# A change to a kernel

A Trainium2 kernel in raw Bass. Each change is traced through the code before it is run; then its result is given, and at the end why.

## The inputs

From the reference program:

~~~python
D_MODEL = 1024
BATCH = 1
SEQ = 512
DEPTH = 1
N_GROUPS = 4
GROUP_WIDTH = D_MODEL // N_GROUPS
HEAD_DIM = 64
GROUP_HEADS = GROUP_WIDTH // HEAD_DIM
CONV_CH = GROUP_WIDTH
CONV_WIDTH = 3
NSA_HEADS = GROUP_HEADS
CMP_LEN = 32
CMP_STRIDE = 16
SLC_LEN = 64
N_SLC = 16
WINDOW = 512
CMP_HIDDEN = GROUP_WIDTH
MLA_HEADS = GROUP_HEADS
Q_LORA = 3 * GROUP_WIDTH // 4
KV_LORA = GROUP_WIDTH // 2
NOPE_DIM = HEAD_DIM
ROPE_DIM = HEAD_DIM // 2
V_DIM = HEAD_DIM
ROPE_THETA = 10000.0
SB_HEADS = GROUP_HEADS
N_BUCKETS = 32
MAX_DISTANCE = 128
D_FF = 4 * D_MODEL
Q_BLOCK = 128
EPS = 1e-6
A_SIZES = [CONV_CH] * 3
NSA_SIZES = [NSA_HEADS * HEAD_DIM] + [HEAD_DIM] * 6 + [3 * NSA_HEADS]
MLA_SIZES = [Q_LORA, KV_LORA, ROPE_DIM]
SB_SIZES = [SB_HEADS * HEAD_DIM] * 3
IN_SIZES = A_SIZES + NSA_SIZES + MLA_SIZES + SB_SIZES
IN_COLS = sum(IN_SIZES)
f32 = jnp.float32
RET_HEADS = 4
RET_DK = 128
RET_DV = 256
RET_CHUNK = 128
GLA_HEADS = 4
GLA_DK = 128
GLA_DV = 256
GLA_RANK = 16
def setup_inputs(seed=0):
    out = dict(first_inputs(seed))
    for name, value in second_inputs(seed + 1).items():
        if name != "x":
            out[name + "_2"] = value
    return out
def setup_inputs(seed=0):
    import zlib
    import numpy as np
    out = dict(_drawn_inputs(seed))
    spreads = {}
    factors = {'conv_b': 3.803,
     'nsa_q_norm': 7.627,
     'nsa_k_norm': 7.966,
     'mla_q_a_norm': 5.567,
     'mla_kv_norm': 3.912,
     'mla_q_norm': 6.123,
     'mla_k_norm': 5.59,
     'norm2_w': 2.71,
     'ret_norm_w_2': 28.0,
     'ret_norm_b_2': 64.0,
     'gla_b_alpha_2': 13.322,
     'gla_norm_w_2': 27.656,
     'attn_sinks_2': 45.512,
     'rel_bias': 3.444,
     'out_norm_w': 3.502,
     'norm_mix_pre_2': 4.314,
     'norm_mix_post_2': 8.0,
     'norm_ffn_pre_2': 7.184,
     'norm_ffn_post_2': 8.0}
    for name, (base, spread) in spreads.items():
        noise = np.random.default_rng([zlib.crc32(name.encode()), seed]).standard_normal(out[name].shape)
        drawn = base * np.exp(spread * noise) if base else spread * noise
        out[name] = __import__('jax').numpy.asarray(drawn.astype(out[name].dtype))
    for name, factor in factors.items():
        out[name] = (out[name] * factor).astype(out[name].dtype)
    return out
~~~

## The kernel

This version passes the check below. Parts that the changes do not touch are left out, as marked.

~~~python
from contextlib import ExitStack
import numpy as np
import concourse.bass as bass
from concourse import mybir
ALU = mybir.AluOpType
ACT = mybir.ActivationFunctionType
F32 = mybir.dt.float32
F32R = mybir.dt.float32r
AX = mybir.AxisListType.X
P = 128
T = 512
N_TAB = 2 * T
# ... lines 13 to 21 left out
HD = 64
N_BUCKETS = 32
QKD = 96
F1 = 4 * D // P
PARTS1 = (6, 12, 14)
MOST1, LAST1 = max(PARTS1), len(PARTS1) - 1
F2 = 2816 // P
# ... lines 29 to 34 stand in the diff
N_ST = NT - 1
RAW = 3
N_ALONE = PARTS1[0]
SPL = 3
PCOL = {}
def _columns():
    at = 0
    for name, n in (("norm1", 8), ("conv_w", 6), ("conv_b", 2), ("nsa_q", 1), ("nsa_k", 2), ("mla_qa", 2),
# ... lines 43 to 45 left out
        PCOL[name] = at
        at += n
    return at
NPCOL = _columns()
SWA_SLOPE = np.exp2(-8.0 * np.arange(1, 17) / 16)
SWA_HEAD = [[(2 * (c // 4) + hf) * 4 + c % 4 for hf in range(2)] for c in range(8)]
IN_PARTS = ("cq", "n2", "pre", "fpre") + tuple(("ret", h) for h in range(1, 4)) + tuple(("gla", h) for h in range(4))
def plan():
# ... lines 54 to 120 left out
    part, ends = together(("kvc", "ksw"))
# ... lines 122 to 175 left out
    part, ends = together([("up1", 0, 0)])
    run([("use_h", "n2"), part(0, KD), ("norm", "n2"), ("st_norm", "n2")] + ends)
    for step in [step for step in order if step[0] == "sb_scores"]:
        at = order.index(step)
# ... lines 180 to 184 left out
    def behind(step, moved):
        for m in moved:
            order.remove(m)
        at = order.index(step) + 1
# ... lines 189 to 221 left out
    part, ends = together([("rq", 0)])
# ... lines 223 to 240 left out
    for h in range(4):
        nxt = (("gq", h + 1), ("gk", h + 1)) if h < 3 else (("gate", 1, 0), ("wq", 0))
# ... lines 243 to 251 left out
        if h < 3:
            put(("gla_scale", h + 1))
        put(("gla_out", h))
    put(("gla_split", 3))
# ... lines 256 to 262 stand in the diff
    for i in range(rounds):
        here = filler[len(filler) * i // rounds:len(filler) * (i + 1) // rounds]
        if i >= 2:
            order.append(("swa_pv",) + groups[i - 2])
        if i < len(groups):
# ... lines 268 to 283 left out
    at = order.index(("swa_turn", 7, 1)) + 1
# ... lines 285 to 297 left out
    part, end = together([("fg", 0, 2)])
# ... lines 299 to 331 left out
RING, BEHIND = {}, {}
def place_weights():
    on, at = [(0, None)] * (2 * SPL), 0
    for n, i in enumerate(SPLIT):
# ... lines 336 to 339 left out
        for m, unit in enumerate(units):
            at = (at + at % size) % (2 * SPL)
# ... lines 342 to 346 left out
            at = (at + size) % (2 * SPL)
# ... lines 348 to 356 left out
        elif not paired and RAW in free:
# ... lines 358 to 384 left out
LAST_MLA = max(n for n, step in enumerate(ORDER) if step[0] == "att_scores" and step[1][0][0] == "mla")
for n, step in enumerate(ORDER):
# ... lines 387 to 392 left out
FIRST_LOADS = 2
U_WEIGHT = {"n1": "norm1", "n2": "norm2", "pre_u": "pre", "fpre": "fpre"}
SEMAPHORES = """x_in0 x_in1 x_in2 x_in3 x_back ones_set r_cols mask_in mixer_in kv_in ksw_in kr_in kr_turn kr_again mla_w zeros table_out const_in wqb_in misc_in late_in alibi_in alibi_s bias_in y_out
w_hi wa_hi w_lo slot_used v_chain s_chain sq_s sq_v rstd rstd_used
# ... lines 397 to 403 stand in the diff
        self.at = {}
        self.n = {}
        self.sem = {}
    def did(self, name, *key, by=1):
        self.n[name] = self.n.get(name, 0) + by
        assert (name, key) not in self.at, (name, key)
        self.at[(name, key)] = self.n[name]
        return self.sem[name], by
    def after(self, name, *key):
        v = self.at.get((name, key)) or self.known.get((name, key))
# ... lines 414 to 419 left out
def _program(ctx, nc, a, known):
    C = Counts(known)
    did, after = C.did, C.after
    for name in SEMAPHORES:
        C.sem[name] = ctx.enter_context(nc.semaphore(name))
# ... lines 425 to 431 left out
    def sb(name, shape, dt=F32):
        return ctx.enter_context(nc.sbuf_tensor(name, shape, dt))
    bank = [ctx.enter_context(nc.psum_tensor(f"bank{b}", [P, 512], F32)) for b in range(8)]
    with nc.sbuf_tensor("t3_lo", [P, KD, T], F32R) as t3_lo:
        pass
    x_sb = sb("x_sb", [P, KD, T])
# ... lines 438 to 447 left out
    with nc.sbuf_tensor("sq_parts", [P, 3, T], F32R) as sq_r:
# ... lines 449 to 456 left out
    with nc.sbuf_tensor("ret_a_lo", [P, 1280], F32R) as ret_a_lo:
        pass
    with nc.sbuf_tensor("ret_a_v", [P, 1280], F32) as ret_a_v:
# ... lines 460 to 463 left out
    def sa(name, shape, dt=F32):
        return area.enter_context(nc.sbuf_tensor(name, shape, dt))
# ... lines 466 to 474 left out
    def se(name, shape, dt=F32):
        return early.enter_context(nc.sbuf_tensor(name, shape, dt))
# ... lines 477 to 486 left out
    part = ExitStack()
    def sp_(name, shape, dt=F32):
        return part.enter_context(nc.sbuf_tensor(name, shape, dt))
# ... lines 490 to 497 left out
    def sm_(name, shape, dt=F32):
        return mla_first.enter_context(nc.sbuf_tensor(name, shape, dt))
# ... lines 500 to 511 left out
    def sn(name, shape, dt=F32):
        return nsa.enter_context(nc.sbuf_tensor(name, shape, dt))
# ... lines 514 to 547 left out
    def ret_parts(what, dt):
        with ExitStack() as s:
            return [s.enter_context(nc.sbuf_tensor(n + what, [P, k, T], dt)) for n, k in (("qf_", 2), ("kf_", 2), ("vt_", NT))]
# ... lines 551 to 557 left out
    def si(name, shape, dt=F32):
        return inner.enter_context(nc.sbuf_tensor(name, shape, dt))
# ... lines 560 to 565 left out
    def sg(name, shape, dt=F32):
        return fp.enter_context(nc.sbuf_tensor(name, shape, dt))
    decay = sg("decay", [P, 4, T])
    ret_a_hi = sg("ret_a_t", [P, 1280], F32R)
    ret_o = (mix_o, att_pt)
    fp.close()
    ga_t = sg("ga_t", [P, T], F32R)
    wa_hl = sg("wa_hl", [P, T], F32R)
    gscan = sg("gscan", [P, T])
    gmask = sg("gmask", [P, P])
    gk_i = sg("gk_i", [P, T])
    g_st = sg("g_st", [P, N_ST, 256])
    g_qs = sg("g_qs", [P, T])
    ga_tok = sg("ga_tok", [P, NT, 3 * GA], F32R)
    wa2 = gk_i
    fp.close()
    g_ln, g_b, g_eb, g_ed = att_l[:, 0], att_l[:, 1], att_l[:, 2], att_l[:, 3]
    g_x = g_ln
    tiles_of = lambda t: t.rearrange("p (m i) -> p m i", i=P)
# ... lines 585 to 594 stand in the diff
    inner.close()
    m_hl = [si("m_hi", [P, KD, T], F32R), si("m_lo", [P, KD, T], F32R)]
    w_extra = si("w_extra", [P, 2, 1024], F32R)
    inner.close()
    mixers.close()
    mixers.enter_context(nc.sbuf_tensor("up to w_late", [P, KD, T], F32))
    w_late = mixers.enter_context(nc.sbuf_tensor("w_late", [P, 2, 1024], F32R))
    mixers.close()
    w_hi, w_lo = [[t[:, r] for r in range(SPL)] + [w_extra[:, n], w_fourth[:, n], w_late[:, n]] for n, t in enumerate(w_ring)]
    f_acc = merged
    N_PE = 4
    hid2 = [si("hid2_hi", [P, MOST2, T], F32R), si("hid2_lo", [P, MOST2, T], F32R)]
    sig2, sig_g = si("sig2", [P, 2, T]), si("sig_g", [P, 2, T])
    x_t = si("x_t", [P, 10, T], F32R)
    w_more2 = si("w_more2", [P, 1024])
# ... lines 610 to 613 left out
    LEFT, RIGHT = halves_t
# ... lines 615 to 627 left out
    def quarter(name, m):
        at = RING[(name, m)]
        half = slice(at % 2 * 512, at % 2 * 512 + 512)
        return w_ring[0][:, at // 2, half], w_ring[1][:, at // 2, half]
# ... lines 632 to 636 left out
    in_rows = lambda t: t.rearrange("p a (b n) -> p (a b) n", b=2)
    t_units = [in_rows(t[:, 2 * n:2 * n + 2]) for t, k in ((u2_lo05, 3), (x_t, 5)) for n in range(k)]
    t_hl = {"n2": [[in_rows(t[:, 2 * n:2 * n + 2]) for n in range(4)] for t in (h_hi, h_lo)],
            "h3": [[in_rows(m_hl[1][:, 2 * n:2 * n + 2]) for n in range(4)],
                   [in_rows(t3_lo[:, 2 * n + 2:2 * n + 4]) for n in range(3)] + [w_extra[:, 0].rearrange("p (k n) -> p k n", k=4)]],
            "fpre": [t_units[0:4], t_units[4:8]]}
# ... lines 643 to 649 stand in the diff
    last_gates = [p for p in PAIR_LIST if p[0] == "pair3"][-1]
    u2_t, q_t, p6_t = [tmp[:, n // 2, halves_t[n % 2]] for n in range(3)]
    def x_quarter(key, k, which):
        if which in (T1, T2, T3, T4):
# ... lines 654 to 664 left out
    def pair_low(n, c):
        return after("hid_d" if by_vector(n, c) else "hid_p", n, c)
# ... lines 667 to 689 left out
    def full(name):
        b, _, k = tenants[name]
        return C.sem[f"bank_full{b}"], k + 1
# ... lines 693 to 695 left out
    def release(name):
        return C.sem[f"bank_free{tenants[name][0]}"], 1
    def ps(name):
        return bank[tenants[name][0]]
# ... lines 700 to 732 left out
    EPS_COL = {"eps": 0, "eps*64": 1, "eps*96": 2, "gn_eps": 3}
# ... lines 734 to 750 left out
        if key in UNNORMED:
            return r_h[0:parts, 0:cols]
        return rstd_t[0:(P if key[0] == "mk" else parts), ring_at[key] % 3, 0:cols]
    def h_free(eng, key):
        last = None
# ... lines 756 to 762 left out
        if last in PAIR_LIST:
            eng.wait_ge(*after("st_pe", last, 6))
# ... lines 765 to 773 left out
    def att(u):
        kind = u[0]
        if kind in ("slc", "win"):
            _, h, qt = u
            pb = HD * (h % 2)
# ... lines 779 to 781 left out
            return dict(q=nq[pb:pb + HD, h // 2, qt * P:(qt + 1) * P], k=k[pb:pb + HD, 0:(qt + 1) * P],
# ... lines 783 to 786 left out
                        bank_last=(kind == "win" and h % 2 == 1 and qt == NT - 1),
                        gate=gates[:, qt, g:g + 1])
        if kind == "mla":
            _, h, qt = u
            return dict(q=mq[:, h, qt * P:(qt + 1) * P], k=mk[:, h, 0:(qt + 1) * P], w=(qt + 1) * P,
                        factor=q_factor[:, qt, h:h + 1],
                        bias=causal[:, (NT - 1 - qt) * P:T],
                        v=[mv[:, kt, h * HD:(h + 1) * HD] for kt in range(qt + 1)],
                        out=("mla_o", h // 2), pb=HD * (h % 2), qt=qt, first=True, last=True,
                        bank_first=(h % 2 == 0 and qt == 0), bank_last=(h % 2 == 1 and qt == NT - 1), gate=None)
    def ret_qk(name):
        n = name[1] % 2
        return [t[:, n] for t in ((qf_hi, qf_lo, qf_v) if name[0] == "rq" else (kf_hi, kf_lo, kf_v))]
    def qk_ready(name):
        return after("qk_lo", name) if name in FROM_U else evacuated(name)
    def ret_tile(t, jt):
        return t[:, SB_OFF[jt]:SB_OFF[jt] + T - jt * P]
# ... lines 804 to 811 stand in the diff
        return att_l[:, 2 * (g % 2) + r // 2, r % 2 * 256:r % 2 * 256 + 256]
    def swa_small(what, g):
        return swa_t[:, what, 4 * g:4 * g + 4].rearrange("p (f j) -> p f j", f=2)
    SWA_MAX, SWA_NEG, SWA_SINK, SWA_SUM, SWA_DEN, SWA_INV = range(6)
# ... lines 816 to 820 left out
    att_at = {u: i for i, u in enumerate(att_order)}
    ATT_RING = 6
    def att_row(u):
# ... lines 824 to 826 left out
        return (x_sb if u[0] == "mla" else tmp)[:, r - 4], par[:, NPCOL + 4 * (r - 4):NPCOL + 4 * (r - 4) + 4]
# ... lines 828 to 833 left out
    SB_OFF = [0, 512, 896, 1152]
# ... lines 835 to 837 left out
    def _(pe):
# ... lines 839 to 848 left out
        def fill(name, ins, keep=False):
            b = tenants[name][0]
            ins.then_inc(C.sem[f"bank_full{b}"], 1)
            n_full[b] += 1
            if not keep:
                filled.append(b)
# ... lines 855 to 860 left out
        def mm(out, lhs, rhs, start, stop, **kw):
            return pe.matmul(out, lhs, rhs, start=start, stop=stop, **kw)
# ... lines 863 to 876 left out
        def down_halves(nm, nk, i0):
# ... lines 878 to 880 left out
            def rows(hf, k0, k1):
# ... lines 882 to 905 left out
        def ms(key, n_src):
# ... lines 907 to 927 left out
            if key[0] == "mq":
                for t in range(NT):
                    last = mm(out[:, t:t + 1], rhs[:, t * P:(t + 1) * P], one[0:parts, 0:1], True, True,
                              skip_group_check=True)
                fill(("ms", key), last)
                return
            rows = P if key[0] == "mk" else parts
# ... lines 935 to 942 left out
        for step in ORDER:
            stage = step[0]
            if stage == "bias_tables":
                pe.wait_ge(C.sem["misc_in"], 16 * N_MISC)
                pe.wait_ge(*after("bcast_v"))
                for n, (c0, p0) in enumerate(TAB):
                    rows = slice(p0, p0 + N_BUCKETS + 1)
# ... lines 950 to 953 left out
            elif stage == "out_end":
# ... lines 955 to 958 left out
                outs = [take(name + (hf,))[:, 0:T // 2] for hf in range(2)]
                sums = [take(("ms", "post", hf))[:, 0:T // 2] for hf in range(2)]
                def rows(hf, k0, k1):
# ... lines 962 to 982 left out
            elif stage == "r_cols":
# ... lines 984 to 987 left out
                for t in range(NT):
                    last = mm(out[:, t:t + 1], r_h[:, t * P:(t + 1) * P], ident[:, 0:1], True, True,
                              skip_group_check=True)
# ... lines 991 to 995 left out
            elif stage == "fmk":
# ... lines 997 to 1002 left out
                if only in (["left"], ["right"]):
                    hf = only == ["right"]
                    side, tail = halves_t[hf], (0,) * (1 - hf)
                    for k in range(k0, k1):
                        wsl = slice(k * P, (k + 1) * P)
                        pe.wait_ge(*after("u_hi", seen_h, k, *tail))
                        for name in names:
                            i = SLOTS[name][0]
                            o = ps(name)[:, side]
                            mm(o, w_hi[RING[i]][:, wsl], xh[k][:, side], k == 0 and not hf, False,
                               skip_group_check=True)
# ... lines 1014 to 1170 left out
            elif stage == "cmp_turn_h":
                pe.wait_ge(*after("cmp_v", "i"))
                out = take("cmp_h")
                for kv in range(2):
                    pe.wait_ge(*evacuated(("cmp_u", kv)))
                    for c in range(2):
                        last = mm(out[:, (2 * kv + c) * 32:(2 * kv + c + 1) * 32], cmp_t[:, kv, c * P:(c + 1) * P], cmp_i[:],
                                  True, True, skip_group_check=True)
# ... lines 1179 to 1191 left out
            elif stage == "cmp_bias":
# ... lines 1193 to 1196 left out
                for qt in range(NT):
                    last = mm(out[:, qt * n:(qt + 1) * n], cb_t[:, qt * P:(qt + 1) * P], flip4, True, True,
                              skip_group_check=True)
                fill("cmp_bias", last)
            elif stage == "cmp_scores":
# ... lines 1202 to 1205 left out
                for qt in range(NT):
                    for j in range(2):
                        for hf in range(2):
                            pb = HD * hf
                            last = mm(ps(("cmp_sc", hf))[:, (qt * 2 + j) * N_CMP:(qt * 2 + j + 1) * N_CMP],
                                      nq[pb:pb + HD, j, qt * P:(qt + 1) * P], cmp_k[pb:pb + HD, 1, 0:N_CMP],
                                      True, True, skip_group_check=True)
# ... lines 1213 to 1220 left out
            elif stage == "att_scores":
# ... lines 1222 to 1229 left out
                for u in step[1]:
                    A = att(u)
                    fill(("sc", u), mm(ps(("sc", u))[:, 0:A["w"]], A["q"], A["k"], True, True))
            elif stage == "att_turn":
                for u in step[1]:
                    A = att(u)
# ... lines 1236 to 1240 left out
            elif stage == "att_pv":
# ... lines 1242 to 1245 left out
                outs = [ps(A["out"])[A["pb"]:A["pb"] + HD, A["qt"] * P:(A["qt"] + 1) * P] for _, A in units]
# ... lines 1247 to 1253 left out
                for u, A in units:
                    pe.wait_ge(*evacuated(("pt", u)))
                n = len(units[0][1]["v"])
                for b in range(n):
                    for (u, A), out in zip(units, outs):
                        last = mm(out, A["v"][b], att_pt[:, att_at[u] % 2, b * P:(b + 1) * P],
                                  A["first"] and b == 0, A["last"] and b == n - 1)
                        if b == n - 1:
                            if A["bank_last"]:
                                fill(A["out"], last)
                            else:
                                last.then_inc(*did("att_done", u))
            elif stage == "swa_scores":
                _, c, g = step
                pe.wait_ge(*evacuated(("wk", 1)))
# ... lines 1269 to 1279 stand in the diff
                for j in range(2):
                    out = take(("swa_pt", c, g, j))
                    for hf in range(2):
                        row = swa_row(c, g, hf, j)
                        for b in range(swa(c, hf, 2 * g + j)["w"] // P):
# ... lines 1285 to 1287 left out
            elif stage == "swa_pv":
# ... lines 1289 to 1292 left out
                for j in range(2):
                    pe.wait_ge(*evacuated(("swa_pt", c, g, j)))
                    qt = 2 * g + j
                    sides = [swa(c, hf, qt) for hf in range(2)]
# ... lines 1297 to 1305 left out
            elif stage == "mla_v":
                pe.wait_ge(*after("rstd_used", "ckv"))
                pe.wait_ge(C.sem["wqb_in"], 16 * N_MLA)
                for n in range(2):
                    out = take(("mv", n))
                    for t in range(2):
                        tt = 2 * n + t
                        last = mm(out[:, t * 256:(t + 1) * 256], ckv[:, tt * P:(tt + 1) * P], wvb[:], True, True,
                                  skip_group_check=True)
# ... lines 1315 to 1323 left out
            elif stage == "sb_scores":
# ... lines 1325 to 1327 left out
                for h in (2 * pair, 2 * pair + 1):
                    pb = HD * (h % 2)
# ... lines 1330 to 1332 left out
                for h in (2 * pair, 2 * pair + 1):
                    fill(("z", h, kt), mm(ps(("z", h, kt))[:, 0:P], ident_r[:], sbm_r[:, 2], False, False,
                                          skip_group_check=True), keep=True)
            elif stage == "sb_exp":
                _, pair, kt = step
                w = T - kt * P
                for h in (2 * pair, 2 * pair + 1):
                    out = take_over(("r", h, kt), ("z", h, kt))
                    for j in range(NT - 1, kt, -1):
                        for half in (sb_hi, sb_lo):
                            mm(out[:, (j - kt) * P:w], sbm_r[:, 1], half[:, h % 2, SB_OFF[j]:SB_OFF[j] + T - j * P],
                               False, False, skip_group_check=True)
                    pe.wait_ge(*after("sb_lo", h, kt))
                    for half in (sb_hi, sb_lo):
                        last = mm(out[:, 0:w], sbm_r[:, 0], half[:, h % 2, SB_OFF[kt]:SB_OFF[kt] + w], False,
                                  half is sb_lo, skip_group_check=True)
                    fill(("r", h, kt), last)
            elif stage == "sb_pv":
# ... lines 1351 to 1354 left out
                for kt in range(NT):
                    w = T - kt * P
                    for h in (2 * pair, 2 * pair + 1):
                        pb = HD * (h % 2)
# ... lines 1359 to 1361 left out
            elif stage == "ret_scores":
# ... lines 1363 to 1367 left out
                ks = slice(jt * P, (jt + 1) * P)
                fill(("rs", h, jt), mm3(out[:, 0:T - jt * P], kh[:, ks], kl[:, ks], qh[:, jt * P:T], ql[:, jt * P:T],
                                        True, True))
            elif stage == "ret_pv":
                h = step[1]
                pe.wait_ge(*evacuated((("rv", h // 2), NT - 1)))
                pe.wait_ge(*after("ra_lo", h, NT - 1))
# ... lines 1375 to 1426 left out
                        fill(("last", c), mm(ps(("last", c))[:, 0:T // 2], ident[:], f_acc[:, c, halves_t[1]], False, True))
            elif stage == "gla_chunks":
                h = step[1]
                pe.wait_ge(*evacuated(("ga_s", h)))
                for e in range(2):
                    out = take(("gla_o", h, e))
                    for m in range(NT):
# ... lines 1434 to 1436 left out
                        if m:
                            pe.wait_ge(*evacuated(("kv", h, m - 1)))
                            last = mm(out[:, ms_], g_st[:, m - 1, e * P:(e + 1) * P], g_qs[:, ms_], False, True,
                                      skip_group_check=True)
                    fill(("gla_o", h, e), last)
    @block.scalar
    def _(act):
# ... lines 1444 to 1452 left out
        act.activation(w_hi[0][:, 512:1024], w_raw[:, 0, 512:1024], ACT.Copy).then_inc(*did("first_hi"))
# ... lines 1454 to 1458 left out
        def copy_out(name, dst, src_ap, scale=1.0):
            act.wait_ge(*full(name))
            act.activation(dst, src_ap, ACT.Copy, scale=scale).then_inc(*release(name))
# ... lines 1462 to 1471 left out
        def square(key, c):
            srcs, parts, cols, one, scale, eps, waits = norms[key]
# ... lines 1474 to 1490 left out
        def last_half_square(hf):
# ... lines 1492 to 1494 left out
            act.activation(f_acc[:, KD - 1, halves_t[hf]], ps(last_f + (hf,))[:, 0:T // 2], ACT.Copy).then_inc(*did("last_c", hf))
# ... lines 1496 to 1504 left out
        def post_rstd(hf):
            r_half = rstd("post")[:, halves_t[hf]]
            act.wait_ge(*full(("ms", "post", hf)))
            act.activation(r_half, ps(("ms", "post", hf))[:, 0:T // 2], ACT.Ln, scale=norms["post"][4],
                           bias=small[:, EPS_COL["eps"], 6:7]).then_inc(*release(("ms", "post", hf)))
            act.wait_ge(*evacuated(("ms", "post", hf)))
            act.activation(r_half, r_half, ACT.Exp, scale=-0.5).then_inc(*did("rstd", "post", hf))
        def norm(key):
            srcs, parts, cols, one, scale, eps, waits = norms[key]
# ... lines 1514 to 1522 left out
            if key == "fpost":
                act.wait_ge(*after("rstd_used", ring_order[ring_at[key] - 3]))
                for hf in range(2):
# ... lines 1526 to 1528 left out
                    act.activation(r_half, total, ACT.Ln, scale=scale,
                                   bias=small[:, EPS_COL[eps], 6:7]).then_inc(*did("last_r", hf))
                    act.wait_ge(*after("last_r", hf))
                    act.activation(total, r_half, ACT.Exp, scale=-0.5).then_inc(*did("rstd", key, hf))
# ... lines 1533 to 1536 left out
            if key[0] == "mq":
                factor = q_factor[:, :, key[1]]
                act.activation(factor, ps(("ms", key))[:, 0:NT], ACT.Ln, scale=scale,
                               bias=small[:, EPS_COL[eps], 6:7]).then_inc(*release(("ms", key)))
                act.wait_ge(*evacuated(("ms", key)))
                act.activation(factor, factor, ACT.Exp, scale=-0.5).then_inc(*did("rstd", key))
                return
            rows = P if key[0] == "mk" else parts
# ... lines 1545 to 1550 left out
            act.activation(rstd(key), ps(("ms", key))[0:rows, 0:cols], ACT.Ln, scale=scale,
                           bias=small[0:rows, e, 6:7]).then_inc(*release(("ms", key)))
            act.wait_ge(*evacuated(("ms", key)))
            act.activation(rstd(key), rstd(key), ACT.Exp, scale=-0.5).then_inc(*did("rstd", key))
        def ready(name, c=None):
# ... lines 1556 to 1562 stand in the diff
            act.wait_ge(*after("st_s", name, {1: 2, 2: 4, 3: 3, 4: 4}[s]))
            act.wait_ge(*slot_done[BEHIND[(name, m)]])
            act.activation(quarter(name, m)[0], s_of(name, s), ACT.Copy).then_inc(*did("st_hi", name, m))
        def raw_hi(name, m):
            b = SLOTS[name][0]
# ... lines 1568 to 1570 left out
            act.activation(quarter(name, m)[0], raw(i)[:, c0:c0 + 512], ACT.Copy).then_inc(*did("wq_hi", name, m))
        def slots_hi(*slots):
            for i in slots:
                act.wait_ge(*landed(i))
                act.wait_ge(*slot_done[BEHIND[i]])
                act.activation(w_hi[RING[i]], raw(i), ACT.Copy).then_inc(*did("wa_hi", i))
        def pair_c11(name):
            r1_free(act, name, 0)
            act.wait_ge(*after("st_pe", name, Q_W12))
            act.activation(r1[:, 0, LEFT], ps((name, "a"))[:, 0:T // 2], ACT.Relu).then_inc(*release((name, "a")))
        def pair_left(name):
# ... lines 1582 to 1585 left out
            act.activation(hid1[0][:, name[2]], r1[:, 0], ACT.Copy).then_inc(*did("hid_s", ("up1", name[1], name[2])))
# ... lines 1587 to 1592 left out
        def pair_p6(name):
            old = pair_before(name)
            if old is not None:
                act.wait_ge(*after("st_u2", old))
            act.wait_ge(*after("st_pe", name, Q_S2))
            act.activation(p6_t, ps((name, "b"))[:, 0:T // 2], ACT.Copy).then_inc(*release((name, "b")))
        def gate_left(name):
            gate_free(act, name)
            act.wait_ge(*after("st_pe", name, Q_W12))
            act.activation(gate_rows(name)[1][:, LEFT], ps((name, "a"))[:, 0:T // 2], ACT.Sigmoid).then_inc(*did("sg", name, 0))
        def gate_right(name):
            g, s, u = gate_rows(name)
            act.wait_ge(*evacuated((name, "c")))
            act.activation(s[:, RIGHT], g[:, RIGHT], ACT.Sigmoid).then_inc(*did("sg", name, 1))
        def gate_high(name):
            act.wait_ge(*after("prod2", name))
            act.activation(hid2[0][:, name[2]], gate_rows(name)[0], ACT.Copy).then_inc(*did("hid_s2", name))
        def last_gate(name):
            act.wait_ge(*after("prod_d2", name, "gate"))
            act.activation(pair_half(name, "c"), gate_rows(name)[0][:, RIGHT], ACT.Sigmoid).then_inc(*did("sg", name, 1))
            for b, side in (("c", RIGHT), ("d", LEFT)):
                act.wait_ge(*after("prod_d2", name, b))
                act.activation(hid2[0][:, name[2], side], pair_half(name, b), ACT.Copy).then_inc(*did("hid_s2", name, b))
        def gates_left(name):
            act.wait_ge(*after("o_ready", 2, KD - 1))
            act.wait_ge(*after("st_pe", name, Q_W12))
            act.activation(gate3[:, name[2], LEFT], ps((name, "a"))[:, 0:T // 2], ACT.Sigmoid).then_inc(*release((name, "a")))
        def gates_right(name):
            act.wait_ge(*evacuated((name, "c")))
            g = gate3[:, name[2], RIGHT]
            act.activation(g, g, ACT.Sigmoid).then_inc(*did("sg", name, 0))
        def gates_second(name):
            act.wait_ge(*evacuated((name, "d")))
            g = gate3[:, name[2] + 1]
            act.activation(g, g, ACT.Sigmoid).then_inc(*did("sg", name, 1))
        def gates_phase(pairs):
# ... lines 1629 to 1647 left out
            act.wait_ge(*after("st_pe", pairs[-1], Q_W22))
            act.dma_start(x_sb[:, 2:KD], a["park"][:, 2:KD]).then_inc(C.sem["x_park"], 16)
            gates_second(pairs[-1])
        def pair_phase(pairs):
# ... lines 1652 to 1654 left out
            up = pairs[0][0] == "pair"
# ... lines 1656 to 1690 left out
        for step in ORDER:
            stage = step[0]
            if stage == "st_norm":
# ... lines 1694 to 1696 left out
                act.activation(r_bank[key][0][:], r_h[:], ACT.Copy).then_inc(*did("st_r", key))
            elif stage == "t3_split":
                act.wait_ge(*after("swa_n", 7, 1))
                for t in (T2, T1, T3, T4):
                    act.wait_ge(*after("st_t", "h3", t))
                    act.activation(t_hl["h3"][0][t], t_sum["h3"][t], ACT.Copy).then_inc(*did("st_xhi", "h3", ("t", t)))
            elif stage in ("st_split", "st_all"):
                key = step[1]
                for t in (T1, T2, T3, T4):
                    if stage == "st_all":
                        slots_hi(*{T1: ACT_HI[0:1], T3: ACT_HI[1:2]}.get(t, ()))
                    act.wait_ge(*after("st_t", key, t))
                    act.activation(t_hl[key][0][t], t_sum[key][t], ACT.Copy).then_inc(*did("st_xhi", key, ("t", t)))
                if stage == "st_all":
                    slots_hi(ACT_HI[2])
            elif stage == "st_x":
# ... lines 1713 to 1715 left out
                for n, (c0, side) in enumerate((X11, X21, X22)):
                    act.activation(x_hi[:, c0:c0 + 4, side], h_norm[key][:, c0:c0 + 4, side], ACT.Copy)\
                       .then_inc(*did("st_xhi", key, n))
# ... lines 1719 to 1729 left out
            elif stage == "sq_parts":
                key = step[1]
                act.wait_ge(*after("sq_v", key, len(norms[key][0]) - 1))
                act.activation(sum_high(key), sq_sum[:], ACT.Copy).then_inc(*did("sq_hi", key))
# ... lines 1734 to 1737 left out
            elif stage == "apply_h":
                for c in range(KD):
                    act.wait_ge(*(after("rstd_used", step[1]) if c == KD - 1 else after("h_t", step[1], c)))
                    act.activation(h_hi[:, c], tmp[:, c % 2], ACT.Copy).then_inc(*did("h_hi", step[1], c))
# ... lines 1742 to 1763 left out
            elif stage == "fm":
                name = step[1]
                key = name[0] if isinstance(name, tuple) else name
                if key == "up1":
# ... lines 1768 to 1771 left out
                    act.activation(hid1[0][:, c], r1[:, n % 2], ACT.Copy).then_inc(*did("hid_s", name))
                elif name in FROM_U:
                    hi, lo, v = ret_qk(name)
                    act.wait_ge(*evacuated(name))
                    act.activation(hi, v, ACT.Copy).then_inc(*did("qk_hi", name))
                elif key in ("rq", "rk"):
# ... lines 1778 to 1780 left out
                    act.activation(ret_qk(name)[0], ps(name)[:], ACT.Copy).then_inc(*did("qk_hi", name))
# ... lines 1782 to 1786 left out
                elif key == "gk":
                    copy_out(name, kf[:, name[1] % 2], ps(name)[:])
# ... lines 1789 to 1798 left out
                    n = sig_at[name]
                    act.wait_ge(*full(name))
                    act.wait_ge(*evacuated(sig_user(n - 2)))
                    functions("sigmoid")
                    act.activation(sig[:, n % 2], ps(name)[:], ACT.Sigmoid).then_inc(*release(name))
# ... lines 1804 to 1810 stand in the diff
                    act.dma_start(kv_raw[0:HD, 1], att_l[HD:P, 0]).then_inc(C.sem["kv_in"], 16)
# ... lines 1812 to 1819 stand in the diff
                    if n >= 2:
                        act.wait_ge(*evacuated(("fu", 0, n - 2)))
                    functions("sigmoid")
                    act.activation(sig_g[:, n % 2], sig2[:, n % 2], ACT.Sigmoid).then_inc(*did("gate_s", name))
            elif stage == "tm":
                _, _, name, _, s, ns = step
                if s < ns - 1:
                    continue
                if name[0] == "rv":
                    act.wait_ge(*full((("down1", LAST1, KD - 1), ("ret_o", 1, 1))[name[1]]))
                    for t in range(NT):
                        act.wait_ge(*after("rv_m", name, t))
                        for g in range(2):
                            gs = slice(g * 256, (g + 1) * 256)
                            ins = act.activation(vt_hi[:, t, gs], ps((name, t))[:, gs], ACT.Identity, bias=v_mean[:, t, g:g + 1])
                        ins.then_inc(*did("rv_hi", name, t))
# ... lines 1836 to 1838 left out
                for t in range(NT):
# ... lines 1840 to 1843 left out
                    elif name == "wv":
                        if t == 0:
                            act.wait_ge(C.sem["x_park"], 16 * N_PARK)
# ... lines 1847 to 1849 left out
                        act.activation(wv[:, t], ps((name, t))[:, 0:256], ACT.Copy).then_inc(*did("ga_hi", t))
                    else:
                        copy_out((name, t), vt[:, t], ps((name, t))[:])
                if name == "v1":
                    act.wait_ge(*evacuated(("v1", NT - 1)))
                    act.activation(gates, v1[:, :, 384:396], ACT.Exp, scale=-1.0).then_inc(*did("cmp_s", "g"))
# ... lines 1856 to 1879 left out
            elif stage == "cmp_turn":
# ... lines 1881 to 1884 left out
                act.activation(sbm_r[:], sbm[:], ACT.Copy).then_inc(*did("sb_r"))
            elif stage == "att_scores":
                functions("exp_ln")
                for u in step[1]:
                    A = att(u)
# ... lines 1890 to 1897 left out
                    else:
                        act.activation(L, L, ACT.Exp, bias=sm[:, 1:2], accum_out=sm[:, 2:3]).then_inc(*did("att_exp", u))
            elif stage == "att_turn":
                for u in step[1]:
                    A = att(u)
# ... lines 1903 to 1909 left out
            elif stage == "att_pv":
                for u in step[1]:
                    A = att(u)
# ... lines 1913 to 1915 left out
            elif stage == "swa_scores":
                _, c, g = step
                if (c, g) == (0, 0):
                    act.wait_ge(C.sem["alibi_in"], 16)
# ... lines 1920 to 2029 left out
                    act.activation(x_sb[:, c, halves_t[1]], ps(("last", c))[:, 0:T // 2], ACT.Copy).then_inc(*did("last_x", c))
# ... lines 2031 to 2042 left out
    def _(dve):
        def chain(ins):
            ins.then_inc(C.sem["v_chain"], 1)
            C.n["v_chain"] = C.n.get("v_chain", 0) + 1
            dve.wait_ge(C.sem["v_chain"], C.n["v_chain"])
        def own(name, *key):
            dve.wait_ge(*after(name, *key))
        def split(t, hi, lo, *event):
            chain(dve.tensor_copy(hi, t))
            dve.tensor_tensor(lo, t, hi.bitcast(F32), ALU.subtract).then_inc(*did(*event))
            own(*event)
# ... lines 2054 to 2067 left out
        def scaled(key, dst, src, w, parts=P):
# ... lines 2069 to 2111 left out
            dve.tensor_tensor(lo, s_of(name, s), hi.bitcast(F32), ALU.subtract).then_inc(*did("st_lo", name, m))
# ... lines 2113 to 2132 left out
        def pair_c12(name, last=False):
# ... lines 2134 to 2178 left out
                    dve.wait_ge(C.sem["x_park"], 16 * N_PARK)
                chain(dve.tensor_tensor(to, a_hi, b_hi, ALU.subtract))
                chain(dve.tensor_tensor(to, to, a_lo, ALU.add))
                dve.tensor_tensor(to, to, b_lo, ALU.subtract).then_inc(*did("st_t", "h3", t))
# ... lines 2183 to 2185 left out
                chain(dve.tensor_tensor(to, a_hi, t_sum["h3"][first], ALU.subtract))
                dve.tensor_tensor(to, to, a_lo, ALU.add).then_inc(*did("st_t", "h3", t))
        def pair_phase(pairs):
# ... lines 2189 to 2227 left out
            for b, side in (("c", RIGHT), ("d", LEFT)):
                own("prod_d2", last, b)
                own("hid_s2", last, b)
                hi, lo = [h[:, last[2], side] for h in hid2]
# ... lines 2232 to 2239 left out
            dve.tensor_tensor(t_sum[key][t], a, b, ALU.subtract).then_inc(*did("st_t", key, t))
        def t_low(key, t):
            own("st_xhi", key, ("t", t))
            hi, lo = t_hl[key][0][t], t_hl[key][1][t]
            dve.tensor_tensor(lo, t_sum[key][t], hi.bitcast(F32), ALU.subtract).then_inc(*did("st_xlo", key, ("t", t)))
# ... lines 2245 to 2270 left out
        for step in ORDER:
# ... lines 2272 to 2299 left out
            elif stage == "t3_split":
                for t in (T2, T1, T3, T4):
                    own("st_xhi", "h3", ("t", t))
                    dve.tensor_tensor(t_hl["h3"][1][t], t_sum["h3"][t], t_hl["h3"][0][t].bitcast(F32), ALU.subtract)\
                       .then_inc(*did("st_xlo", "h3", ("t", t)))
# ... lines 2305 to 2333 left out
            elif stage == "u_half":
# ... lines 2335 to 2339 left out
                dve.scalar_tensor_tensor(out=u_of[key][1][c][:, side], in0=norms[key][0][c][:, side],
                                         scalar=col(U_WEIGHT[key], c), in1=u_of[key][0][c].bitcast(F32)[:, side],
                                         op0=ALU.mult, op1=ALU.subtract).then_inc(*did("h_ready", key, c, *tail))
# ... lines 2343 to 2381 left out
            elif stage == "fm":
# ... lines 2383 to 2404 left out
                    dve.wait_ge(*evacuated(name))
                elif name == "cqr":
                    dve.wait_ge(*full(name))
                    own("zeros")
# ... lines 2409 to 2414 stand in the diff
                    v = conv_t[:, 0, 2:2 + T]
                    if key == "ac":
                        if c == 0:
                            chain(dve.memset(conv_t, 0.0))
# ... lines 2419 to 2426 left out
                elif name in FROM_U:
                    dve.wait_ge(*full(name))
                    hi, lo, v = ret_qk(name)
# ... lines 2430 to 2432 left out
                    dve.tensor_tensor(lo, v, hi.bitcast(F32), ALU.subtract).then_inc(*did("qk_lo", name))
                elif key in ("rq", "rk"):
                    hi, lo, v = ret_qk(name)
                    own("qk_hi", name)
                    dve.tensor_tensor(lo, ps(name)[:], hi.bitcast(F32), ALU.subtract).then_inc(*release(name))
                elif key == "wout":
# ... lines 2439 to 2442 left out
                    dve.tensor_tensor(x_sb[:, c], ps(name)[:], x_sb[:, c], ALU.add).then_inc(*release(name))
# ... lines 2444 to 2459 left out
                elif key == "br":
                    _, b, m = name
                    dve.wait_ge(*full(name))
                    if b == 2 and m >= G_ALONE:
                        pair, e = ("pair3", 0, m - m % 2), m % 2
                        dve.wait_ge(*after("sg", pair, e))
# ... lines 2466 to 2503 left out
            elif stage == "tm" and step[2][0] == "rv":
# ... lines 2505 to 2515 left out
                for t in range(NT):
# ... lines 2517 to 2519 left out
                    dve.tensor_scalar(v_mean[:, t], v_mean[:, t], -1 / 256, None, ALU.mult).then_inc(*did("rv_m", name, t))
# ... lines 2521 to 2530 left out
            elif stage == "ga_turn":
                own("wa_hi2")
                rows = slice(2 * GA, 3 * GA)
                dve.tensor_tensor(wa_hl[rows], wa2[rows], wa_hl[rows].bitcast(F32), ALU.subtract).then_inc(*did("wa_lo"))
# ... lines 2535 to 2686 left out
                                                       ps(("swa_sc", c, g, hf))[:, 256 * j:256 * j + A["w"]], A["bias"],
# ... lines 2688 to 2774 left out
                                      ret_tile(ret_a_hi, j).bitcast(F32), ALU.subtract).then_inc(*did("ra_lo", h, j))
# ... lines 2776 to 2882 left out
                    dve.wait_ge(C.sem["x_park"], 16 * (N_PARK + 2))
# ... lines 2884 to 2944 left out
            pool.tensor_tensor(g[:, RIGHT], g[:, RIGHT], s[:, RIGHT], ALU.mult).then_inc(*did("g_right", name))
# ... lines 2946 to 2948 left out
            pool.tensor_tensor(g, g, u, ALU.mult).then_inc(*did("prod2", name))
# ... lines 2950 to 3017 left out
        for hf, chunks in enumerate((range(KD - 2), range(N_PE, KD - 1))):
# ... lines 3019 to 3172 left out
    at = np.concatenate([[0], np.cumsum(sizes)])
    ab, ac, au, nq, kc, vc, ks, vs, kw, vw, ng, cq, ckv, kr, sq, sk, sv = [
        w1[:, at[i]:at[i + 1]] for i in range(len(sizes))]
# ... lines 3176 to 3198 left out
    at = np.concatenate([[0], np.cumsum(sizes)])
# ... lines 3200 to 3247 left out
    parts = [cols(v["norm1_w"][0]),
             np.concatenate([cols(v["conv_w"][0, k]) for k in range(3)], 1), cols(v["conv_b"][0]),
             twice(v["nsa_q_norm"][0]), twice(v["nsa_k_norm"][0, 0]),
             v["nsa_k_norm"][0, 1:3].reshape(P, 1),
             cols(v["mla_q_a_norm"][0]), cols(v["mla_kv_norm"][0]), stacked(v["mla_q_norm"][0]),
             stacked(v["mla_k_norm"][0]), cols(v["out_norm_w"][0]), cols(v["norm2_w"][0]),
# ... lines 3254 to 3258 left out
    return np.ascontiguousarray(np.concatenate(parts, axis=1).astype(f))
# ... lines 3260 to 3294 left out
~~~

## The check

Each version is built for the chip and then run in the instruction-level simulator with its race detector on. The run must end, and the outputs must be finite and agree with the reference within bounds. A version can fail by a data race, a semaphore race, a deadlock, NaN or inf, wrong values, a read of memory that it has not written, or a refusal by the build. The simulator fills memory that was never written with NaN and refuses most reads of bytes that still belong to an earlier tile. The race detector takes semaphore waits and drains, with what follows from them, as order. Queue order serves between TensorE's matmuls and transposes, except in the row-tile case below; on another engine it does not order a compute instruction's write after an earlier compute instruction's read, whatever the distance. It also counts as data races, when nothing orders them, two engines on one PSUM bank and 32-partition quadrant, reads included; two matmuls from different row tiles of one tiling mode into one bank and quadrant; and two Pool instructions in which different Q7 cores both read or both write the same 16 partitions, the cores being counted from each operand's start partition. A wait on an engine's compute instruction covers its earlier compute instructions. Most reads of SBUF or PSUM bytes last written under another tensor's name are refused, padding included.

## Change 1, to the kernel above

~~~diff
--- before.py
+++ after.py
@@ -29,6 +29,7 @@
 PARTS2 = (7, 8, 7)
 MOST2, LAST2 = max(PARTS2), len(PARTS2) - 1
 GC = 64
+SWA_RING = 2
 G_ALONE = 2
 T1, T2, T3, T4 = range(4)
 GA = 16
@@ -256,7 +257,7 @@
     filler = branch(1, whole=quarters)[4:]
     run([F(("wk", c)) for c in range(2)] + filler[:4])
     del filler[:4]
-    for c, at in ((1, 0), (2, 3), (3, 5), (4, 8), (5, 10), (6, 13), (7, 15)):
+    for c, at in ((1, 0), (2, 2), (3, 4), (4, 7), (5, 9), (6, 11), (7, 14)):
         filler[4 * at:4 * at] = quarters(("wq", c))
     groups = [(c, g) for c in range(8) for g in range(2)]
     rounds = len(groups) + 2
@@ -397,7 +398,7 @@
 h_t h_hi hy_hi u_hi h_ready bcast_v gate_v sq_hi sq_lo cmpx cmp_s cmp_v att_n att_exp att_p att_done
 mla_k mla_q sb_sp sb_r sb_lo sb_exp conv_y p_conv hid_s hid x_ready ret_done
 o_ready o_hi m_ready gla_v gla_s gla_done gla_t gate_s swa_neg swa_m swa_n swa_s swa_p swa_done table last_t last_x last_sum last_f last_r last_c last_l last_y first_hi first_lo
-st_h st_t st_xhi st_xlo st_s st_hi st_lo st_pe st_u2 st_q st_c22 hid_p hid_d st_r wq_hi sg prod2 prod_d2 g_right hid_s2 hid_p2 x_park ga_hi wa_hi2 wa_lo qk_hi qk_lo rv_hi rv_m ra_hi ra_lo""".split()
+st_h st_t st_xhi st_xlo st_s st_hi st_lo st_pe st_u2 st_q st_c22 hid_p hid_d st_r wq_hi sg prod2 prod_d2 g_right hid_s2 hid_p2 x_park swq_hi ga_hi wa_hi2 wa_lo qk_hi qk_lo rv_hi rv_m ra_hi ra_lo""".split()
 class Counts:
     def __init__(self, known):
         self.known = known
@@ -585,10 +586,14 @@
     gk_t = att_pt[:, 0].rearrange("p (m k) -> p m k", m=NT)
     ga_m = att_pt[:, 1].rearrange("p (m i) -> p m i", m=NT)
     inner.close()
+    with nc.sbuf_tensor("wq_hi", [P, 8, T], F32R) as wq_hi:
+        pass
     wq = si("wq", [P, 8, T])
-    wk = si("wk", [P, 2, T])
+    wk_hi = si("wk_hi", [P, 2, T], F32R)
     wv = x_sb[:, 0:2].rearrange("p a (t c) -> p (a t) c", c=256)
-    alibi = si("alibi", [P, 16, 256])
+    alibi = si("alibi", [P, 2 * SWA_RING, 256])
+    alibi_one = si("alibi_one", [P, 256])
+    wk_lo, wq_lo = si("wk_lo", [P, 2, T], F32R), si("wq_lo", [P, SWA_RING, T], F32R)
     w_more3 = si("w_more3", [P, 1024])
     swa_t = r_h[:, 0:64].rearrange("p (a b) -> p a b", a=8)
     swa_o = wq
@@ -643,7 +648,7 @@
     h_norm = {"n2": x_norm, "fpre": merged}
     t_sum = {"n2": [in_rows(x_sums[:, 2 * n:2 * n + 2]) for n in range(4)]}
     t_sum["fpre"] = [in_rows(sig[:]), w_more2[:].rearrange("p (k n) -> p k n", k=4)] * 2
-    t_sum["h3"] = [in_rows(x_sb[:, 2 * n + 2:2 * n + 4]) for n in range(3)] + [alibi[:, 12:16]]
+    t_sum["h3"] = [in_rows(x_sb[:, 2 * n + 2:2 * n + 4]) for n in range(3)] + [alibi[:, 0:4]]
     KEY_OF = {"pair": "n2", "pair3": "h3", "pair2": "fpre"}
     u_of["h3"] = lin_src["h"]
     gate3 = swa_o
@@ -804,8 +809,11 @@
     def swa(c, hf, qt):
         pb, lo = HD * hf, max(0, qt - 1)
         kv = 2 * (c // 4) + hf
-        return dict(q=wq[pb:pb + HD, c, qt * P:(qt + 1) * P], k=wk[pb:pb + HD, c // 4, lo * P:(qt + 1) * P],
-                    w=(qt + 1 - lo) * P, bias=alibi[:, 2 * c + hf, (0 if qt else P):2 * P],
+        rows, qs, ks = slice(pb, pb + HD), slice(qt * P, (qt + 1) * P), slice(lo * P, (qt + 1) * P)
+        qh, ql = wq_hi[rows, c, qs], wq_lo[rows, c % SWA_RING, qs]
+        kh, kl = wk_hi[rows, c // 4, ks], wk_lo[rows, c // 4, ks]
+        return dict(parts=((qh, kh), (qh, kl), (ql, kh)),
+                    w=(qt + 1 - lo) * P, bias=alibi[:, 2 * (c % SWA_RING) + hf, (0 if qt else P):2 * P],
                     v=[wv[:, kt, kv * HD:(kv + 1) * HD] for kt in range(lo, qt + 1)], pb=pb)
     def swa_row(c, g, hf, j):
         r = 2 * hf + j
@@ -1269,11 +1277,13 @@
                 pe.wait_ge(*evacuated(("wq", c)))
                 outs = [take(("swa_sc", c, g, hf)) for hf in range(2)]
                 for j in range(2):
-                    for hf in range(2):
-                        A = swa(c, hf, 2 * g + j)
-                        last = mm(outs[hf][:, 256 * j:256 * j + A["w"]], A["q"], A["k"], True, True, skip_group_check=True)
-                        if j == 1:
-                            fill(("swa_sc", c, g, hf), last)
+                    sides = [swa(c, hf, 2 * g + j) for hf in range(2)]
+                    for part in range(3):
+                        for hf, A in enumerate(sides):
+                            last = mm(outs[hf][:, 256 * j:256 * j + A["w"]], *A["parts"][part], part == 0, part == 2,
+                                      skip_group_check=True)
+                            if (j, part) == (1, 2):
+                                fill(("swa_sc", c, g, hf), last)
             elif stage == "swa_turn":
                 _, c, g = step
                 pe.wait_ge(*after("swa_p", c, g))
@@ -1556,7 +1566,7 @@
             act.wait_ge(*after(name, c))
         def distance_bias(c):
             for k in (2 * c, 2 * c + 1):
-                act.activation(alibi[:, k], alibi[:, 15], ACT.Copy, scale=float(SWA_SLOPE[SWA_HEAD[c][k % 2]]))\
+                act.activation(alibi[:, k % (2 * SWA_RING)], alibi_one[:], ACT.Copy, scale=float(SWA_SLOPE[SWA_HEAD[c][k % 2]]))\
                    .then_inc(*did("alibi_s", k))
         def sum_hi(name, s):
             m = Q_OF_S[s]
@@ -1804,7 +1814,8 @@
                 elif key == "wq":
                     if name[1] == 0:
                         act.wait_ge(*full(("gla_o", 3, 1)))
-                    copy_out(name, wq[:, name[1]], ps(name)[:], scale=HD ** -0.5)
+                    act.wait_ge(*full(name))
+                    act.activation(wq_hi[:, name[1]], ps(name)[:], ACT.Copy, scale=HD ** -0.5).then_inc(*did("swq_hi", name))
                 elif name == "kvc":
                     act.wait_ge(*evacuated(name))
                     act.dma_start(kv_raw[HD:P, 0, 0:T - 1], kv_raw[0:HD, 0, 1:T]).then_inc(C.sem["kv_in"], 16)
@@ -1812,8 +1823,9 @@
                 elif key == "wk":
                     if name[1] == 0:
                         act.wait_ge(*after("o_ready", 1, KD - 1))
-                        act.dma_start(alibi[:, 15], a["alibi"]).then_inc(C.sem["alibi_in"], 16)
-                    copy_out(name, wk[:, name[1]], ps(name)[:])
+                        act.dma_start(alibi_one[:], a["alibi"]).then_inc(C.sem["alibi_in"], 16)
+                    act.wait_ge(*full(name))
+                    act.activation(wk_hi[:, name[1]], ps(name)[:], ACT.Copy).then_inc(*did("swq_hi", name))
                 elif key == "fg":
                     n = name[2]
                     act.wait_ge(*evacuated(name))
@@ -2409,6 +2421,18 @@
                     dve.tensor_tensor(cq[0:HD, 1], ps(name)[0:HD, :], r_h[0:HD], ALU.mult)
                     dve.tensor_tensor(kr[HD:QKD, 0], ps(name)[HD:QKD, :], r_h[HD:QKD], ALU.mult).then_inc(*release(name))
                     dve.wait_ge(*evacuated(name))
+                elif key in ("wq", "wk"):
+                    c = name[1]
+                    own("swq_hi", name)
+                    if key == "wk":
+                        dve.tensor_tensor(wk_lo[:, c], ps(name)[:], wk_hi[:, c].bitcast(F32), ALU.subtract)\
+                           .then_inc(*release(name))
+                        continue
+                    if c >= SWA_RING:
+                        dve.wait_ge(*full(("swa_sc", c - SWA_RING, 1, 1)))
+                    dve.scalar_tensor_tensor(out=wq_lo[:, c % SWA_RING], in0=ps(name)[:], scalar=HD ** -0.5,
+                                             in1=wq_hi[:, c].bitcast(F32), op0=ALU.mult, op1=ALU.subtract)\
+                       .then_inc(*release(name))
                 elif key in ("ac", "au", "ab"):
                     c = name[1]
                     dve.wait_ge(*full(name))
~~~

### Trace

1. The hunks, in order.
- `SWA_RING = 2` is new.
- In `plan()`, the `("wq", c)` quarters move to earlier filler positions.
- Semaphore `swq_hi` is added.
- Layout: `wq_hi` aliases `wq`. `wk` becomes `wk_hi`. `alibi` shrinks from 16 to 4 rows. `alibi_one`, `wk_lo` and `wq_lo` are new. `w_more3` moves.
- `t_sum["h3"][3]` becomes `alibi[:, 0:4]`, previously `alibi[:, 12:16]`.
- `swa()` returns three operand pairs, and its bias comes from a ring.
- TensorE runs three matmuls per score block.
- `distance_bias` writes the ring from `alibi_one`.
- ScalarE writes the high parts and increments `swq_hi`.
- VectorE writes the low parts and releases the PSUM bank.

2. Schedule positions. The insertions run in ascending `at` = 0, 2, 4, 7, 9, 11, 14, in units of four entries, all into the list left after `del filler[:4]`. `("wq", c)` is still before its scores only if rounds divide suitably. With 18 rounds, the scores of c begin at round 2c. The filler length comes from `branch`, which is left out. The move is to earlier positions, so q cannot arrive later than its old place relative to the remaining filler.

   Could the earlier position deadlock on the low ring? VectorE at `("wq", c)` waits for `full(("swa_sc", c - SWA_RING, 1, 1))`. For c = 2 that is the score of (0, 1), issued in round 1. Whether the c = 2 filler lies after round 1 depends on the left-out length, so this stays open.

3. Semaphore and release. Each `did("swq_hi", name)` has a distinct key. ScalarE is the sole incrementer: wq 0, then wk 0 and 1, then wq 1 to 7. VectorE executes `own("swq_hi", name)` before it reads the high part and the bank. The two PSUM readers are therefore ordered, and the bank is released once, by VectorE, after the later reader. PE waits `evacuated(("wq", c))` and `evacuated(("wk", 1))`, which covers both parts. Closed.

4. Operands. `scalar_tensor_tensor` takes one PSUM tensor, an immediate, and one SBUF tensor, which meets the limit of one PSUM tensor input for VectorE. For wq, hi = round(q/8) and lo = q/8 - hi. The scale 64**-0.5 is 0.125 in both places. The matmul operands are all F32R, and hi/lo begin at partition 0 or 64 alike. Sum: qh·kh + qh·kl + ql·kh, with start at part 0 and stop at part 2. Closed.

   Do the two hf streams clash on accumulation? `outs[0]` and `outs[1]` are separate tenants, taken separately. Within one bank, j = 0 finishes all three parts before j = 1 starts, so the clear made by j = 1's first matmul finds no open group. The Trainium skill says under PSUM that a first matmul clears bits over the bank, not data. Closed.

5. `wq_hi` under `wq`. `wq_hi` opens at the inner base and is released, then `wq` takes the same 16384 bytes. `swa_o = wq` is written for chunk c only after the PV product, which needs the scores of that group. Bytes are then rewritten under `wq` and read as `swa_o`. The high part's last read is by the scores. Nothing printed contradicts this.

6. Bytes per partition from the inner base.

   Old:
   - `wq` 0–16384
   - `wk` 16384–20480
   - `alibi` 20480–36864
   - `w_more3` 36864–40960

   New:
   - `wq` 0–16384
   - `wk_hi` 16384–20480
   - `alibi` 20480–24576
   - `alibi_one` 24576–25600
   - `wk_lo` 25600–29696
   - `wq_lo` 29696–33792
   - `w_more3` 33792–37888

   The area shrinks by 3072, so space is no problem.

7. The next tenants of the same stack follow `inner.close()`: `m_hi` 0–16384, `m_lo` 16384–32768, `w_extra` 32768–40960. The high parts of the h3 sums are `in_rows(m_hl[1][:, 2 * n:2 * n + 2])`:
   - T1 at 16384–20480
   - T2 at 20480–24576
   - T3 at 24576–28672
   - T4 at 28672–32768

   The low part of T4 is `w_extra[:, 0]`, at 32768–36864.

   Where does the T4 sum itself lie? The old `alibi[:, 12:16]` starts at 20480 + 12 × 1024 = 32768, exactly the low T4 place. The subtraction there was in place and clear of every high part. The new `alibi[:, 0:4]` is 20480–24576, exactly the high part of T2.

8. Follow `t3_split`. ScalarE runs `for t in (T2, T1, T3, T4)`. The first trip waits `after("st_t", "h3", T2)` and writes `m_lo[:, 2:4]`, over all 4096 bytes of the T4 sum. The fourth trip waits `st_t` of T4 and reads `t_sum["h3"][T4]`, the same bytes under the name `alibi`. No printed line saves the T4 sum in between. VectorE's low loop reads it again for `t_hl["h3"][1][t]`.

   If the T4 sum was written before ScalarE's T2 trip, the fourth trip reads bytes last written under `m_lo`, which the check refuses. If it was written after, it destroys T2's high part. TensorE would then read `m_lo` bytes last written as `alibi`, and VectorE's write would be unordered with ScalarE's unless a left-out wait orders it.

9. Which of the two? ScalarE waits for `swa_n(7, 1)` and, separately, for `st_t` of T2. If the sums came after `swa_n(7, 1)` on VectorE, the second wait alone would cover the first. The separate wait points to sums issued before that step. So T4 is probably written before ScalarE's first trip. The call place is left out, so a race remains possible.

10. `w_more3` was under `w_extra[:, 1]` only. It now overlaps 33792–36864 of `w_extra[:, 0]`, the low T4 destination. A weight still staged there would be overwritten by `t3_split`. Its users are left out.

11. Bias ring. `distance_bias(c)` for c ≥ 2 overwrites the slots of c - 2 and carries no wait of its own. The call sites are left out after `alibi_in`. Calls spread one column ahead would be ordered by the softmax waits, while eight calls at once would not. Undecided, and it would show as a race. The final slots do hold k = 12 to 15 in rows 0–3, so the index change at `t_sum` is consistent as indices and wrong only as an address.

12. Weighing. The overlap of the T4 sum with T2's high part is certain from the printed allocation order, and either order of the two writes breaks the kernel. The most likely first sign is a refused read of `alibi` bytes last written as `m_lo`. Second is a data race between the two writes or on `w_more3`. A failure is forecast.

Verdict before the run: it reads memory that it has not written, or goes out of bounds (chance of passing: 5 in 100).

### Result

The version failed with a data race.

~~~text
RaceCondition: Single-core race (core 0)
WRITE(m_lo) without proper synchronization with prior op WRITE(alibi) which is DVE instruction #1209, but this WRITE is only synchronized with DVE instructions through #1207.
Prior Instruction I-16475 : DVE TensorTensor wait:S[v_chain]>=156 out=[dt.float32@alibi_set:[[1024, 128], [1, 1024]]] in=[dt.float32@alibi_set:[[1024, 128], [1, 1024]], dt.float32@h_lo_set+2048:[[4096, 128], [512, 4], [1, 256]]] op=AluOpType.add  update:S[st_t]++1
Current Instruction I-13078 : ACT Activation wait:S[st_t]>=6 out=[dt.float32r@m_lo_set+1024:[[4096, 128], [1, 1024]]] in=[dt.float32@x_sb_set+2048:[[4096, 128], [1, 1024]], 0, 1, 0] func=ActivationFunctionType.Copy  update:S[st_xhi]++1
~~~

## Trying a fix

Steps 7 to 9 found this fault; the run picks the race. ACT's T2 write, `m_lo` offset 1024, waits `st_t` 6 and is synchronized with DVE only through #1207; #1209 writes the T4 sum to `alibi`. Both are inner bytes 20480 to 24576. Restore the sum to 32768 and `w_more3` to 36864, also curing step 10.

~~~diff
--- before.py
+++ after.py
@@ -592,7 +592,9 @@
     wk_hi = si("wk_hi", [P, 2, T], F32R)
     wv = x_sb[:, 0:2].rearrange("p a (t c) -> p (a t) c", c=256)
+    wq_lo = si("wq_lo", [P, SWA_RING, T], F32R)
+    alibi_one = si("alibi_one", [P, 256])
+    wk_lo = si("wk_lo", [P, 2, T], F32R)
+    si("up to alibi", [P, 3, 256])
     alibi = si("alibi", [P, 2 * SWA_RING, 256])
-    alibi_one = si("alibi_one", [P, 256])
-    wk_lo, wq_lo = si("wk_lo", [P, 2, T], F32R), si("wq_lo", [P, SWA_RING, T], F32R)
     w_more3 = si("w_more3", [P, 1024])
     swa_t = r_h[:, 0:64].rearrange("p (a b) -> p a b", a=8)
~~~

From 20480: `wq_lo` 4096 bytes, `alibi_one` 1024, `wk_lo` 4096, an unused 3072, then `alibi` at 32768 and `w_more3` at 36864, ending at 40960 as before the change. The T4 sum again matches `w_extra[:, 0]` and misses `m_lo`. `m_lo` now covers `wq_lo`, `wk_lo` and `alibi_one`, whose last readers likely precede `swa_n(7, 1)`. Left-out earlier tenants under `wq_lo`, or a fault behind the first, remain the risk. Chance of passing: 85 in 100.

The patched version read memory that it had not written, or went out of bounds.

~~~text
RuntimeError: Attempt to read data for sbuf tensor mix_o (id: 101) accessed memory that's potentially conflicting with
  - wq_lo (line 560, 
~~~

### A second try, on top of the first

The first cause held, but its patch fell short by choosing a bad place. The message names a read of `mix_o` and bytes of `wq_lo`. Patch one put `wq_lo` at inner bytes 20480 to 24576, first written at `("wq", 0)`; `mix_o`, likely still holding the last GLA output, is read later. Change 1 had `wq_lo` at 29696, and `alibi` at 20480, likely first written later, and got past this point. So the early tensors need their places from change 1. Only the T4 sum must lie at 32768, under `w_extra[:, 0]`. It is written after the scores of (7, 1), so it can be a tensor of its own over the tail of `wq_lo`. `w_more3` keeps 36864, after 3072 unused bytes.

~~~diff
--- before.py
+++ after.py
@@ -587,4 +587,7 @@
     ga_m = att_pt[:, 1].rearrange("p (m i) -> p m i", m=NT)
     inner.close()
+    si("up to t4_sum", [P, 32, 256])
+    t4_sum = si("t4_sum", [P, 4, 256])
+    inner.close()
     with nc.sbuf_tensor("wq_hi", [P, 8, T], F32R) as wq_hi:
         pass
@@ -592,9 +595,8 @@
     wk_hi = si("wk_hi", [P, 2, T], F32R)
     wv = x_sb[:, 0:2].rearrange("p a (t c) -> p (a t) c", c=256)
-    wq_lo = si("wq_lo", [P, SWA_RING, T], F32R)
+    alibi = si("alibi", [P, 2 * SWA_RING, 256])
     alibi_one = si("alibi_one", [P, 256])
-    wk_lo = si("wk_lo", [P, 2, T], F32R)
-    si("up to alibi", [P, 3, 256])
-    alibi = si("alibi", [P, 2 * SWA_RING, 256])
+    wk_lo, wq_lo = si("wk_lo", [P, 2, T], F32R), si("wq_lo", [P, SWA_RING, T], F32R)
+    si("up to w_more3", [P, 3, 256])
     w_more3 = si("w_more3", [P, 1024])
     swa_t = r_h[:, 0:64].rearrange("p (a b) -> p a b", a=8)
@@ -651,5 +653,5 @@
     t_sum = {"n2": [in_rows(x_sums[:, 2 * n:2 * n + 2]) for n in range(4)]}
     t_sum["fpre"] = [in_rows(sig[:]), w_more2[:].rearrange("p (k n) -> p k n", k=4)] * 2
-    t_sum["h3"] = [in_rows(x_sb[:, 2 * n + 2:2 * n + 4]) for n in range(3)] + [alibi[:, 0:4]]
+    t_sum["h3"] = [in_rows(x_sb[:, 2 * n + 2:2 * n + 4]) for n in range(3)] + [t4_sum[:, 0:4]]
     KEY_OF = {"pair": "n2", "pair3": "h3", "pair2": "fpre"}
     u_of["h3"] = lin_src["h"]
~~~

`wq_lo` leaves the bytes of `mix_o`. `t4_sum` at 32768 to 36864 misses `m_lo` and coincides with `w_extra[:, 0]`; the slice `t4_sum[:, 0:4]` gives the operand form that `alibi[:, 0:4]` had. Its overlap with `wq_lo`, 32768 to 33792, is last read by TensorE for the scores of (7, 1), which VectorE has likely waited for. The area still ends at 40960. A left-out user, or a later fault, remains possible. Chance of passing: 80 in 100.

The patched version passed the check.

The pass confirms the separate T4 sum and the restored early places together. It cures the overlap, adds no wait and keeps the change; the patched version was not run on a chip. It gives up 3072 saved bytes. `w_more3` was not tested alone. "must lie at 32768" is too strong: any free bytes clear of `m_lo` would do, with the low part either clear of them or exactly in place, as here. "the early tensors need their places from change 1" is also more than the message shows: it names only `wq_lo`, and patch one had left `alibi_one` and `wk_lo` at their places from change 1. The contents of `mix_o` and "written after the scores of (7, 1)" rested on left-out lines.

## Why change 1 failed

The deciding rule is the checker's: a wait on an engine's compute instruction covers it and that engine's earlier compute instructions, so ACT's wait for T2's sum leaves VectorE's later write of T4's sum unordered. Before the change no such order was needed, because T4's sum lay beyond `m_lo`.

A chip would be harmed, by the code alone: one order destroys T4's sum before its fourth-trip read, the other destroys T2's high part (not run).

The first patch made a second fault of its own. The rule is that the check refuses most reads, under an earlier tensor's name, of bytes that another tensor has taken. A move inside a shared area must therefore respect earlier tenants as well as later ones.

The trace in hindsight. Steps 7 and 8 found the overlap with correct addresses. Step 9 chose the wrong symptom. It argued that "The separate wait points to sums issued before that step" and step 12 then ranked the refused read first, with a race second.

A wait's presence shows what it covers, not where other sums stand. If `swa_n(7, 1)` is VectorE's, as step 9 took it, a T4 sum issued before it would have been covered by ACT's wait on it; the message shows the sum outside that cover, so for T4 the argument was false. Even with T4's sum written first, ACT's T2 write comes before the fourth-trip read. That write waits on `after("st_t", "h3", T2)` and `swa_n(7, 1)`, while T4 has its own `did("st_t", "h3", t)`. Testing the first overlapping write against those two waits would have shown that neither names T4's sum, which is reason to rank the race ahead of any later read. Where VectorE issues the sums is left out, so only the message settles that neither wait covers it.

Step 10's overlap was real as addresses. The patched version returns `w_more3` to 36864–40960, wholly under `w_extra[:, 1]`; whether the overlap would have failed was not run. The doubts of steps 2 and 11 concern lines that the patched version keeps, and it passed the check.

To carry over. When a buffer shrinks and a slice of it also serves as scratch for a later phase, compute that slice's new byte range against every later tenant of the stack, and check any tensor moved to make room against the earlier tenants. Where two writes overlap, test which wait orders the later one before predicting a stale read further on.
